# A change to a kernel

A Trainium2 kernel in raw Bass. Each change is traced through the code before it is run; then its result is given, and at the end why.

## The inputs

From the reference program:

~~~python
D_MODEL = 1024
BATCH = 1
SEQ = 256
DEPTH = 2
N_A_LAYERS = DEPTH // 2
N_B_LAYERS = DEPTH - N_A_LAYERS
POOL_WINDOWS = (2, 4, 8, 16)
N_POOL_GROUPS = len(POOL_WINDOWS)
POOL_GROUP = D_MODEL // N_POOL_GROUPS
HEAD_DIM = 128
N_HEADS = D_MODEL // HEAD_DIM
MOBA_BLOCK = 256
MOBA_TOPK = 3
Q_CHUNK = 64
D_FF = ((8 * D_MODEL // 3 + 255) // 256) * 256
ROPE_THETA = 10000.0
EPS = 1e-6
N_SUBLAYERS = 3
N_MOD = 3 * N_SUBLAYERS
MACARON_WEIGHT = 0.5
DEPTH_2 = 1
CHUNK = 64
Q_BLOCK = 128
SSM_WIDTH = 1024
SSM_GROUP = 16
SSM_GROUPS = SSM_WIDTH // SSM_GROUP
SSM_STATE = 64
DT_MIN = 1e-3
DT_MAX = 1e-1
MLA_HEADS = 16
QK_NOPE = 64
QK_ROPE = 32
V_HEAD = 64
Q_LORA = 256
KV_LORA = 256
MLA_WIDTH = MLA_HEADS * V_HEAD
ROPE_BASE = 10000.0
IN_SPLITS = (SSM_WIDTH, SSM_WIDTH, Q_LORA, KV_LORA, QK_ROPE, MLA_WIDTH, D_MODEL, D_MODEL)
IN_WIDTH = sum(IN_SPLITS)
_drawn_inputs = setup_inputs
def setup_inputs(seed=0):
    out = dict(first_inputs(seed))
    for name, value in second_inputs(seed + 1).items():
        if name != "x":
            out[name + "_2"] = value
    return out
def setup_inputs(seed=0):
    import zlib
    import numpy as np
    out = dict(_drawn_inputs(seed))
    spreads = {}
    factors = {'kv_norm': 5.585,
     'k_norm': 8.0,
     'q_norm': 8.0,
     'b_ada_2': 5.838,
     'g_pre_2': 8.0,
     'ssm_log_dt_2': 31.88,
     'ssm_a_re_2': 64.0,
     'ssm_a_im_2': 24.328,
     'ssm_b_re_2': 36.48,
     'ssm_b_im_2': 36.208,
     'ssm_c_re_2': 35.024,
     'ssm_c_im_2': 37.456,
     'b_glu_2': 64.0,
     'g_q_norm_2': 8.0,
     'g_kv_norm_2': 8.0,
     'g_post_2': 64.0}
    for name, (base, spread) in spreads.items():
        noise = np.random.default_rng([zlib.crc32(name.encode()), seed]).standard_normal(out[name].shape)
        drawn = base * np.exp(spread * noise) if base else spread * noise
        out[name] = __import__('jax').numpy.asarray(drawn.astype(out[name].dtype))
    for name, factor in factors.items():
        out[name] = (out[name] * factor).astype(out[name].dtype)
    return out
~~~

## The kernel

This version passes the check below. Parts that the changes do not touch are left out, as marked.

~~~python
from contextlib import ExitStack
import numpy as np
import concourse.bass as bass
from concourse import mybir
F32 = mybir.dt.float32
F32R = mybir.dt.float32r
I32 = mybir.dt.int32
ALU = mybir.AluOpType
ACT = mybir.ActivationFunctionType
AX = mybir.AxisListType.X
P = 128
D = 1024
KT = D // P
T = 256
FFN_TILES = 22
# ... lines 16 to 24 left out
UNIT, N_UNITS = {}, 0
for _name, _n in PHASES:
    UNIT[_name] = N_UNITS
    N_UNITS += _n
FFN_BASE = [UNIT[f"ffn{f}"] for f in range(4)]
# ... lines 30 to 33 left out
SEGMENTS = [[(1, "silu"), (3, "silu"), (1, "silu")]] * 2 + [[(1, "silu")] * 5] + [
    [(1, "silu"), (1, "c2"), (1, "c2"), (1, "c2"), (1, None)]]
G_FFN = [4, 16, 27, 38]
# ... lines 37 to 43 left out
TILE, OWNER = {}, []
for _name, _n, _who in TILES:
    TILE[_name] = len(OWNER)
# ... lines 47 to 80 left out
NCH = T // STEP
# ... lines 82 to 89 left out
def zm_tile(n):
# ... lines 91 to 100 stand in the diff
            return ctx.enter_context(nc.sbuf_tensor(name, shape, dt))
        def sem(name):
            return ctx.enter_context(nc.semaphore(name))
        land = sb("land", [P, LAND, WIDTH])
# ... lines 105 to 112 stand in the diff
        h_lo = sb("h_lo", [P, 2, T], F32R)
        vecs = sb("vecs", [P, NV])
        cons = sb("cons", [P, NC_])
        rh = sb("rh", [P, 2 * T])
# ... lines 117 to 119 left out
        coef = sb("coef", [P, 9, 32])
        mods = sb("mods", [P, N_MOD])
        eps_root = sb("eps_root", [P, 1])[:]
# ... lines 123 to 132 left out
        def region(kb, shape):
            return region_at(kb * 256, shape)
        rx = region(36, [T])
        g_land = region(0, [2, 4, D])
# ... lines 137 to 142 stand in the diff
        qT = region(64, [HEADS_1, T])
        t_kv = region(64, [KT, T])
        band = region(44, [4, BAND + P])
        pool_z = region(64, [2, D])
# ... lines 147 to 181 left out
        mrg = region(48, [KT, T])
# ... lines 183 to 194 stand in the diff
        a_dram = scratch("a_dram", (32, 2 * P))
# ... lines 196 to 201 left out
        lo_done = sem("lo_done")
        used = sem("used")
# ... lines 204 to 211 left out
        a_turned, a_copied, a_stored, a_in = sem("a_turned"), sem("a_copied"), sem("a_stored"), sem("a_in")
# ... lines 213 to 216 left out
        freed = {"d": sem("freed_d"), "a": sem("freed_a")}
        part_done = sem("part_done")
        x_upd = sem("x_upd")
        sq_sum = sem("sq_sum")
# ... lines 221 to 226 stand in the diff
        k_bank, k_out_a, k_out_d = sem("k_bank"), sem("k_out_a"), sem("k_out_d")
# ... lines 228 to 246 left out
        done_sem = {"used": used, "part": part_done}
# ... lines 248 to 250 left out
        def wait_freed(eng, o):
            who, n = freed_count(o)
            eng.wait_ge(freed[who], n)
        def vec(name, a=0, n=1):
            return vecs[:, VEC[name] + a:VEC[name] + a + n]
        def con(name, n):
            return cons[:, CON[name]:CON[name] + n]
        ident, ones = con("ident", P), con("ones", P)
        cos1, sin1 = con("cos1", T), con("sin1", T)
        STAGE = [(M_LAYER[0], 8 + M_LAYER[0], ("norm_g", 0)), (24, 32, ("norm_g", 8)), (48, 56, ("norm_g", 16)),
                 (M_KV, M_KV + 8, ("kv_norm", 0)), (88, 96, ("norm_g", 24)), (112, 120, ("norm_g", 32)),
                 (136, 144, ("norm_g", 40)), (M_2, M_2 + 8, ("g_pre", 0))]
        N_STAGES = len(STAGE)
        def wait_bank(eng, o):
            if o >= 2:
                who, n = freed_count(o - 2)
                eng.wait_ge(freed[who], n)
# ... lines 268 to 271 left out
        def split_hi(act, u, i=0):
            act.wait_ge(landed[u % LAND], i * (16 * 12 // LAND) + 16 * (u // LAND + 1))
            if u >= RING:
                act.wait_ge(used, i * 12 + (u - RING + 1))
            nc.scalar.copy(w_hi[:, u % RING], land[:, u % LAND]).then_inc(hi_done, 1)
        def split_lo(dve, u, i=0):
            dve.wait_ge(hi_done, i * 12 + (u + 1))
            nc.vector.tensor_tensor(w_lo[:, u % RING], land[:, u % LAND], w_hi[:, u % RING].bitcast(F32),
                                    ALU.subtract).then_inc(lo_done, 1)
        def products(pe, outs, pairs, start=True, stop=True, **kw):
            last = None
            for n, (lh, ll, rh, rl) in enumerate(pairs):
                first, end = start and n == 0, stop and n == len(pairs) - 1
                nc.tensor.matmul(outs, lh, rh, start=first, stop=False, **kw)
                nc.tensor.matmul(outs, lh, rl, start=False, stop=False, **kw)
                last = nc.tensor.matmul(outs, ll, rh, start=False, stop=end, **kw)
            return last
        def w_tile(u, a, n):
            return w_hi[:, u % RING, a:a + n], w_lo[:, u % RING, a:a + n]
# ... lines 291 to 443 left out
        def _(pe):
            def sum_squares(n):
                if n:
                    pe.wait_ge(rt_done, n)
                for k in range(KT):
                    pe.wait_ge(sq_done, KT * n + k + 1)
                    m = nc.tensor.matmul(nrm[:, 0:T], ones, t_buf[:, k], start=(k == 0), stop=(k == KT - 1))
                m.then_inc(nrm_done, 1)
            def keep_busy(n, rows=cos1):
                for _ in range(n):
                    nc.tensor.matmul(yT[7], ones, rows, start=True, stop=True)
# ... lines 455 to 463 left out
            def first_units(u, outs, hi, lo, before, fresh=(0, 1, 2), paired=True):
                def high(c, k):
                    lh, ll = w_tile(u + c, k * P, P)
                    nc.tensor.matmul(outs[c], lh, hi[:, k], start=(k == 0 and c in fresh), stop=False,
                                     skip_group_check=True)
                    nc.tensor.matmul(outs[c], ll, hi[:, k], start=False, stop=False, skip_group_check=True)
                pe.wait_ge(lo_done, u + (2 if paired else 1))
                for k in range(KT):
                    pe.wait_ge(xh_done, before + k + 1)
                    for c in range(2 if paired else 1):
                        high(c, k)
                for c in range(2 if paired else 1, 3):
                    pe.wait_ge(lo_done, u + c + 1)
                    for k in range(KT):
                        high(c, k)
                for c in range(3):
                    for k in range(KT):
                        if c == 0:
                            pe.wait_ge(xl_done, before + k + 1)
                        m = nc.tensor.matmul(outs[c], w_tile(u + c, k * P, P)[0], lo[:, k], start=False,
                                             stop=(k == KT - 1), skip_group_check=True)
                    m.then_inc(used, 1)
# ... lines 486 to 489 left out
            def late_columns(u, o, hi, lo, sem_, before, late=1):
                early = KT - late
                for c in range(2):
                    wait_bank(pe, o + c)
                    pe.wait_ge(lo_done, u + c + 1)
                    for k in range(early):
                        if c == 0:
                            pe.wait_ge(sem_, before + k + 1)
                        products(pe, tiles[:, (o + c) % 2, 0:T], [(*w_tile(u + c, k * P, P), hi[:, k], lo[:, k])],
                                 start=(k == 0), stop=False)
                for c in range(2):
                    for k in range(early, KT):
                        if c == 0:
                            pe.wait_ge(sem_, before + k + 1)
# ... lines 504 to 510 stand in the diff
            def up_unit(j, u, i, hi, lo):
                pe.wait_ge(lo_done, i * 12 + (u + 1))
                m = products(pe, tiles[:, j % 2, T:2 * T],
                             [(*w_tile(u, k * P, P), hi[:, k], lo[:, k]) for k in range(KT)])
                m.then_inc(used, 1)
            def out_unit(f, j, u, i, per):
                pe.wait_ge(lo_done, i * 12 + (u + 1))
# ... lines 518 to 524 stand in the diff
                m.then_inc(used, 1)
            def turn_keys(c, bank):
                pe.wait_ge(k_roped, 2)
                for h in range(2):
                    for tt in range(2):
# ... lines 530 to 535 stand in the diff
                wait_bank(pe, o0)
# ... lines 537 to 562 stand in the diff
                    if n0 + g:
                        pe.wait_ge(sm_done, n0 + g)
# ... lines 565 to 610 left out
            for q in range(2):
                u = UNIT["pool"] + q
                pe.wait_ge(lo_done, u + 1)
                for g in range(2):
                    k0 = 4 * q + 2 * g
                    pe.wait_ge(xl_done, KT * 1 + k0 + 2)
                    for tt in range(2):
                        rows = [(x_hi[:, k0 + k, tt * P:(tt + 1) * P], x_lo[:, k0 + k, tt * P:(tt + 1) * P],
# ... lines 619 to 623 left out
            for n in range(KT):
# ... lines 625 to 627 left out
                nc.tensor.matmul(tiles[:, o % 2, 0:BAND], pool_z[:, 0, n * P:(n + 1) * P], band[:, g, 0:BAND],
                                 start=True, stop=False, skip_group_check=True)
# ... lines 630 to 638 stand in the diff
                for k in range(KT):
                    u = UNIT["kv"] + KT * part + k
                    pe.wait_ge(lo_done, u + 1)
                    if part == 0:
                        pe.wait_ge(xl_done, KT * 3 + k + 1)
                    for tt in range(2):
                        rows = (x_hi[:, k, tt * P:(tt + 1) * P], x_lo[:, k, tt * P:(tt + 1) * P])
# ... lines 646 to 742 left out
            for h in range(3, HEADS_1):
# ... lines 744 to 746 left out
                o_rows(h - 3)
# ... lines 748 to 756 stand in the diff
                if f == 0:
# ... lines 758 to 882 left out
        def _(act):
            chain = [0]
            def link(ins):
                chain[0] += 1
                ins.then_inc(act_s, 1)
                act.wait_ge(act_s, chain[0])
# ... lines 889 to 891 left out
            def squares(n, ready, last_unit=None, beside=None):
                nc.scalar.activation(eps_root, con("eps", 1), ACT.Sqrt)
                for k in range(KT):
                    ready(k)
                    nc.scalar.square(t_buf[:, k], x[:, k]).then_inc(sq_done, 1)
                    if beside is not None and k < KT - 1:
                        split_hi(act, beside + k)
                act.wait_ge(nrm_done, n + 1)
                nc.scalar.activation(rx, nrm[:, 0:T], ACT.Sqrt, bias=con("eps", 1), scale=1.0 / D).then_inc(rt_done, 1)
                if last_unit is not None:
                    split_hi(act, last_unit)
                if beside is not None:
                    split_hi(act, beside + KT - 1)
            def norm_hi(stage):
# ... lines 906 to 914 stand in the diff
                    nd = OWNER[:TILE[f"ffn{f}"]].count("d")
                    if nd + j - 1 > 0:
                        act.wait_ge(freed["d"], i * per + (nd + j - 1))
                nc.scalar.activation(silu_b[:, j % 2], tiles[:, j % 2, 0:T], ACT.Silu).then_inc(silu_done, 1)
            def key_steps(part, m):
# ... lines 920 to 925 left out
                elif (part, m) == (1, 0):
                    nc.scalar.activation(q_r[:, 0], q_r[:, 0], ACT.Sqrt, bias=con("eps", 1),
                                         scale=1.0 / HEAD_DIM).then_inc(k_rooted, 1)
                elif part == 1 and m >= 2 or part == 2 and m < 2:
                    act.wait_ge(k_factor, 1)
                    n = 4 * (part - 1) + m - 2
                    for c, tt, head in cols[4 * n:4 * n + 4]:
                        nc.scalar.activation(k_raw[:, tt, head], k_raw[:, tt, head], ACT.Identity,
                                             scale=q_r[:, 0, c:c + 1]).then_inc(k_scaled, 1)
                elif (part, m) == (4, 2):
                    keys_out(0, nrm[:])
            def keys_out(c, bank):
                act.wait_ge(k_turn, c + 1)
                nc.scalar.copy(kT[:, 2 * c:2 * c + 2].rearrange("p h t -> p (h t)"), bank).then_inc(kT_done, 1)
            def ffn(f, pre):
                base = FFN_BASE[f]
# ... lines 942 to 961 stand in the diff
            def tile_of(name, n):
                return tiles[:, (TILE[name] + n) % 2, 0:T]
            def exps(n, g, ws, scale):
                sm, pt = ws[g % 2]
                act.wait_ge(mx_done, n + 1)
                for h in range(2):
                    for qt, cols in SEEN:
                        r = 2 * qt + h
                        nc.scalar.activation(sm[:, h, cols], sm[:, h, cols], ACT.Exp, bias=att_s[:, g % 2, 4 + r:5 + r],
                                             scale=scale, accum_out=att_s[:, g % 2, 8 + r:9 + r]).then_inc(ex_done, 1)
# ... lines 972 to 994 left out
            squares(1, lambda k: act.wait_ge(x_upd, k + 1))
            norm_hi(1)
            split_hi(act, UNIT["ffn1"] + 1)
            act.wait_ge(used, UNIT["pool"] + 1)
            for tt in range(2):
                nc.scalar.copy(pool_z[:, tt, 0:512], acc4[:, 2 * tt]).then_inc(pz_done, 1)
            act.wait_ge(used, UNIT["pool"] + 2)
# ... lines 1002 to 1010 stand in the diff
            for h in range(16):
                if h == 15:
                    act.wait_ge(xl_done, KT * 5)
                    for c in range(2):
                        act.wait_ge(k_bank, c + 1)
                        nc.scalar.copy(k_raw[:, 0, c * 512:(c + 1) * 512], acc4[:, c]).then_inc(k_out_a, 1)
# ... lines 1017 to 1080 left out
            for h in range(3, HEADS_1):
                probs_head(h)
                if h + 1 < HEADS_1:
                    exp_head(h + 1)
                out_hi(h)
# ... lines 1086 to 1094 stand in the diff
            act.wait_ge(k_done, 1)
            nc.scalar.copy(ksb.rearrange("p f m -> p (f m)"), acc4[:, 3]).then_inc(k_copied, 1)
# ... lines 1097 to 1219 left out
        def _(dve):
# ... lines 1221 to 1223 left out
            def link(ins):
                chain[0] += 1
                ins.then_inc(dve_s, 1)
                dve.wait_ge(dve_s, chain[0])
            def g_part(b, q, vector, i=0):
                rows = g_land[:, b % 2, q]
                dve.wait_ge(g_quarter[b % 2][q], i * 16 + 16 * (b // 2 + 1))
                V.scalar_tensor_tensor(out=rows, in0=rows, scalar=1.0, in1=c_rows[vector], op0=ALU.mult, op1=ALU.mult,
                                       accum_out=mods[:, bass.ds(i * 8 + (4 * b + q), 1)]).then_inc(g_done, 1)
            def g_block(b):
# ... lines 1234 to 1251 stand in the diff
                if isinstance(weight, float):
                    link(V.tensor_scalar(coef[:, stage, 16:24], coef[:, stage, 24:32], 1.0, weight, ALU.add, ALU.mult))
                else:
                    link(V.scalar_tensor_tensor(out=coef[:, stage, 16:24], in0=coef[:, stage, 24:32], scalar=1.0,
                                                in1=weight, op0=ALU.add, op1=ALU.mult))
            def norm_coef(stage):
                sh, sc, (gname, g0) = STAGE[stage]
                dve.wait_ge(g_done, 4 * blocks[0])
                link(V.tensor_tensor(coef[:, stage, 24:32], mods[:, sc:sc + 8], vec("bias", sc, 8), ALU.add))
                link(V.scalar_tensor_tensor(out=coef[:, stage, 0:8], in0=coef[:, stage, 24:32], scalar=1.0,
                                            in1=vec(gname, g0, 8), op0=ALU.add, op1=ALU.mult))
                V.tensor_tensor(coef[:, stage, 8:16], mods[:, sh:sh + 8], vec("bias", sh, 8),
                                ALU.add).then_inc(coef_done, 1)
                dve.wait_ge(coef_done, stage + 1)
            def root(n):
                dve.wait_ge(rt_done, n + 1)
                link(V.reciprocal(rx, rx))
            def norm_t(stage):
                for k in range(KT):
                    norm_tile(stage, k, t_buf)
                for k in range(KT):
                    norm_lo(stage, k, t_buf, x_hi, x_lo)
            def norm_tile(stage, k, t):
                V.scalar_tensor_tensor(out=t[:, k], in0=x[:, k], scalar=coef[:, stage, k:k + 1], in1=rx,
                                       op0=ALU.mult, op1=ALU.mult).then_inc(t_done, 1)
# ... lines 1277 to 1283 stand in the diff
                V.scalar_tensor_tensor(out=x[:, k], in0=src, scalar=coef[:, stage, 16 + k:17 + k], in1=x[:, k],
                                       op0=ALU.mult, op1=ALU.add).then_inc(signal, 1)
# ... lines 1286 to 1300 left out
            def out_part(n):
# ... lines 1302 to 1315 left out
                elif k:
                    V.tensor_tensor(ca[:, 1, :, k], ca_m[0][:, 1], ca_m[1][:, 0], ALU.subtract).then_inc(ca_done, 1)
                else:
# ... lines 1319 to 1328 stand in the diff
                    V.reciprocal(ssm_s[:, 12], ssm_s[:, 12]).then_inc(den_done, 1)
                j0 = 2
                for part, (reps, vector) in enumerate(SEGMENTS[f]):
                    if f == 3 and part == 1:
                        dve.wait_ge(g_done, 4 * b)
# ... lines 1334 to 1342 stand in the diff
                                    g_part(b + m // 2, 2 * (m % 2), vector, i)
                                if not vector:
# ... lines 1345 to 1351 stand in the diff
                                g_part(b + m // 2, 2 * (m % 2) + 1, vector, i)
# ... lines 1353 to 1364 stand in the diff
                for k in range(KT):
                    if k < KT - 2:
                        dve.wait_ge(y_bank, 3 * f + (3 if f == 3 else 0) + k // 2 + 1)
                    else:
                        dve.wait_ge(used, base + 66)
# ... lines 1370 to 1387 left out
            def rng(name, a, b):
                return range(UNIT[name] + a, UNIT[name] + b)
# ... lines 1390 to 1395 left out
            for k in range(0, KT, 2):
                for c in range(2):
                    norm_tile(1, k + c, t_buf)
                for c in range(2):
                    norm_lo(1, k + c, t_buf, x_hi, x_lo)
# ... lines 1401 to 1415 stand in the diff
                if k:
                    norm_lo(3, k - 1, t_buf, x_hi, x_lo)
            norm_lo(3, KT - 1, t_buf, x_hi, x_lo)
# ... lines 1419 to 1513 left out
            def out_lo(h):
                dve.wait_ge(ah_done, h + 1)
                V.tensor_tensor(a_lo[:, h], av_bank[:, 0:T], a_hi[:, h].bitcast(F32), ALU.subtract).then_inc(av1_lo, 1)
            root(4)
            norm_t(5)
# ... lines 1519 to 1524 stand in the diff
            q_rope(1)
# ... lines 1526 to 1555 left out
            for k in range(KT):
                if k < KT - 2:
                    dve.wait_ge(y_bank, 9 + k // 2 + 1)
                else:
# ... lines 1560 to 1568 stand in the diff
                for _ in range(n):
                    if next_unit[0] < N_UNITS:
                        split_lo(dve, next_unit[0])
                        next_unit[0] += 1
            def a_part(k, src, ah, signal):
                dve.wait_ge(ah_done, ah)
                V.tensor_tensor(a_lo[:, k], src, a_hi[:, k].bitcast(F32), ALU.subtract).then_inc(signal, 1)
# ... lines 1576 to 1580 left out
            link(V.tensor_tensor(coef[:, 8, 24:32], mods[:, 176:184], vec("bias", 176, 8), ALU.add))
# ... lines 1582 to 1727 left out
            dve.wait_ge(sq_done, KT * 7 + 1)
            for n in range(1, KT - 1):
                dve.wait_ge(sq_done, KT * 7 + n + 1)
                V.tensor_tensor(t_buf[:, 0], t_buf[:, 0], t_buf[:, n], ALU.add).then_inc(sq_sum, 1)
                dve.wait_ge(sq_sum, n)
            root(7)
# ... lines 1734 to 1740 stand in the diff
            chain = [0]
            G = nc.gpsimd
            def link(ins):
                chain[0] += 1
                ins.then_inc(pool_s, 1)
                pool.wait_ge(pool_s, chain[0])
# ... lines 1747 to 1852 left out
            for k in range(4):
                (cs, sn), z = rot_t[k % 2], ssm_z[k % 2]
                rows = lambda t: t.rearrange("p (j c) -> p j c", c=NCH)[:, :, 0:NCH - 1]
# ... lines 1856 to 1865 left out
def columns(w):
    k, n = w.shape
# ... lines 1868 to 1880 stand in the diff
def constants():
# ... lines 1882 to 1901 left out
    rows, t = np.arange(P)[:, None], np.arange(T)[None, :]
# ... lines 1903 to 1905 left out
        for part, (first, cols) in enumerate(((0, slice(0, BAND)), (P, slice(P, T)))):
# ... lines 1907 to 1914 left out
def kernel(**inp):
    import concourse.bacc as bacc
    from concourse.bass_utils import run_bass_kernel_spmd
# ... lines 1918 to 1930 stand in the diff
        turned(a["w_q_up_2"][0].reshape(2, P, 4, 4, QK_2)).transpose(2, 1, 0, 3, 4).reshape(4, P, -1),
# ... lines 1932 to 1946 left out
    bias = np.concatenate([a["ada_b"][0], a["kv_ada_b"], a["ada_b"][1], a["b_ada_2"][0]])
# ... lines 1948 to 1956 left out
    for c, part in enumerate(("re", "im")):
# ... lines 1958 to 1986 left out
~~~

## The check

Each version is built for the chip and then run in the instruction-level simulator with its race detector on. The run must end, and the outputs must be finite and agree with the reference within bounds. A version can fail by a data race, a semaphore race, a deadlock, NaN or inf, wrong values, a read of memory that it has not written, or a refusal by the build. The simulator fills memory that was never written with NaN and refuses most reads of bytes that still belong to an earlier tile.

## Change 1, to the kernel above

~~~diff
--- before.py
+++ after.py
@@ -91,10 +91,18 @@
     return TILE["att2+zm"] + 2 * n + 1
 def att2_tile(g):
     return TILE["att2+zm"] + 2 * g
-def g_unit(base, j):
-    return base + (2 * j if j < 2 else 3 * j - 1)
-def o_unit(base, j):
-    return base + (65 if j == FFN_TILES - 1 else 3 * j + 4)
+LATE = (1, 3)
+LATE_STAGE = {1: 2, 3: 6}
+def g_unit(f, j):
+    return FFN_BASE[f] + (2 * j if j < 2 else 3 * j - (2 if f in LATE else 1))
+def u_unit(f, j):
+    return FFN_BASE[f] + (2 * j + 1 if j < 2 else 3 * j)
+def o_unit(f, j):
+    if f in LATE:
+        return FFN_BASE[f] + (3 * j + 5 if j < FFN_TILES - 2 else 44 + j)
+    return FFN_BASE[f] + (65 if j == FFN_TILES - 1 else 3 * j + 4)
+def rows_before(stage):
+    return KT * sum(n not in LATE_STAGE.values() for n in range(stage))
 def build_program(nc, stream, gstream, c_rows_d, k_tab_d, vecs_d, cons_d, mask2_d, band_d, xin, pos_d, ssm_bw, ssm_bn, ssm_c, out):
     with ExitStack() as ctx:
         def sb(name, shape, dt=F32):
@@ -105,8 +113,10 @@
         w_hi = sb("w_hi", [P, RING, WIDTH], F32R)
         w_lo = sb("w_lo", [P, RING, WIDTH], F32R)
         x = sb("x", [P, KT, T])
-        x_hi = sb("x_hi", [P, KT, T], F32R)
-        x_lo = sb("x_lo", [P, KT, T], F32R)
+        xs_hi = sb("xs_hi", [P, KT, T + 2], F32R)
+        xs_lo = sb("xs_lo", [P, KT, T + 2], F32R)
+        x_hi, x_lo = xs_hi[:, :, 0:T], xs_lo[:, :, 0:T]
+        shift_s = sb("shift_s", [P, 2, 2])
         a_hi = sb("a_hi", [P, KT, T], F32R)
         a_lo = sb("a_lo", [P, KT, T], F32R)
         h_hi = sb("h_hi", [P, 2, T], F32R)
@@ -137,6 +147,8 @@
         c_rows = {"silu": region(78, [D]), "c2": region(32, [D])}
         silu_b = region(36, [2, T])
         hid = region(38, [2, T])
+        gate_up = region(36, [2, 2, T])
+        rx_late = rh[:, 0:T]
         kT = region(40, [HEADS_1, T])
         v1 = region(48, [2, D])
         t_buf = region(56, [KT, T])
@@ -183,12 +195,12 @@
         gs_t = region(16, [KT, T])
         o_raw = region(8, [KT, T])
         acc4 = ctx.enter_context(nc.psum_tensor("acc4", [P, 4, 512], F32))
-        tiles = ctx.enter_context(nc.psum_tensor("tiles", [P, 2, 512], F32))
-        nrm = ctx.enter_context(nc.psum_tensor("nrm", [P, 512], F32))
-        av_bank = ctx.enter_context(nc.psum_tensor("av_bank", [P, 512], F32))
+        quad = ctx.enter_context(nc.psum_tensor("quad", [P, 4, 512], F32))
+        tiles, nrm, av_bank = quad[:, 0:2], quad[:, 2], quad[:, 3]
         yT = [acc4[:, n // 2, (n % 2) * T:(n % 2 + 1) * T] for n in range(KT)]
         y_out = [nrm, av_bank]
         third = acc4[:, 0, 0:T]
+        late_sum = acc4[:, 3, 0:T]
         qacc = [acc4[:, h % 4, (h // 4) * T:(h // 4 + 1) * T] for h in range(HEADS_1)]
         def scratch(name, shape):
             return nc.dram_tensor(name, shape, F32, kind="Internal").ap()
@@ -221,6 +233,8 @@
         sq_done, nrm_done, rt_done = sem("sq_done"), sem("nrm_done"), sem("rt_done")
         t_done, xh_done, xl_done = sem("t_done"), sem("xh_done"), sem("xl_done")
         silu_done, hh_done, h_done = sem("silu_done"), sem("hh_done"), sem("h_done")
+        shift_cols, sq_pair, scaled_done, late_hh = sem("shift_cols"), sem("sq_pair"), sem("scaled_done"), sem("late_hh")
+        shifts_out = sem("shifts_out")
         dve_s, act_s, pool_s = sem("dve_s"), sem("act_s"), sem("pool_s")
         csilu_done, ang_done, sin_done = sem("csilu_done"), sem("ang_done"), sem("sin_done")
         v_bank, v_out_a, v_out_d = sem("v_bank"), sem("v_out_a"), sem("v_out_d")
@@ -504,7 +518,7 @@
                         m = products(pe, tiles[:, (o + c) % 2, 0:T],
                                      [(*w_tile(u + c, k * P, P), hi[:, k], lo[:, k])], start=False, stop=(k == KT - 1))
                     m.then_inc(used, 1)
-            def gate_unit(base, j, u, i, hi, lo):
+            def gate_unit(j, u, i, hi, lo):
                 pe.wait_ge(lo_done, i * 12 + (u + 1))
                 m = products(pe, tiles[:, j % 2, 0:T], [(*w_tile(u, k * P, P), hi[:, k], lo[:, k]) for k in range(KT)])
                 m.then_inc(used, 1)
@@ -518,7 +532,7 @@
                 pe.wait_ge(h_done, i * per + (FFN_TILES * f + j + 1))
                 for n in range(KT):
                     m = products(pe, yT[n], [(*w_tile(u, n * P, P), h_hi[:, j % 2], h_lo[:, j % 2])],
-                                 start=(j == 0 and per == 0 and n % 2 == 0),
+                                 start=(j == 0 and n % 2 == 0),
                                  stop=(j == FFN_TILES - 1 and per == 0), skip_group_check=True)
                     if j == FFN_TILES - 1 and n % 2 and n < KT - 1:
                         m.then_inc(y_bank, 1)
@@ -530,6 +544,36 @@
                         col, head = (2 * h + tt) * P, 2 * c + h
                         m = nc.tensor.transpose(bank[:, col:col + P], k_raw[:, tt, head * P:(head + 1) * P], ident)
                 m.then_inc(k_turn, 1)
+            def late_unit(bank, u, i):
+                pe.wait_ge(lo_done, i * 12 + (u + 1))
+                m = products(pe, quad[:, bank, 0:T + 2],
+                             [(*w_tile(u, k * P, P), xs_hi[:, k], xs_lo[:, k]) for k in range(KT)])
+                m.then_inc(used, 1)
+            def ffn_late(f, stage):
+                base, o0, e = FFN_BASE[f], TILE[f"ffn{f}"], LATE.index(f)
+                nd = OWNER[:o0].count("d")
+                wait_bank(pe, o0)
+                wait_bank(pe, o0 + 1)
+                pe.wait_ge(shift_cols, 2 * (e + 1))
+                first_units(base, [quad[:, b, 0:T + 2] for b in range(3)], xs_hi, xs_lo, KT * stage)
+                for k in range(0, KT, 2):
+                    pe.wait_ge(sq_pair, 4 * e + k // 2 + 1)
+                    m = nc.tensor.matmul(late_sum, ones, t_buf[:, k], start=(k == 0), stop=(k == KT - 2))
+                m.then_inc(nrm_done, 1)
+                late_unit(3, base + 3, 0)
+                j0 = 2
+                for part, (reps, _) in enumerate(SEGMENTS[f]):
+                    with pe.Fori(0, reps) as i:
+                        for m in range(4):
+                            j = j0 + m
+                            pe.wait_ge(silu_done, i * 4 + (FFN_TILES * f + j - 1))
+                            late_unit(2 * (j % 2), g_unit(f, j), i)
+                            out_unit(f, j - 2, o_unit(f, j - 2), i, 4)
+                            pe.wait_ge(freed["d"], i * 4 + (nd + j - 1))
+                            late_unit(2 * (j % 2) + 1, u_unit(f, j), i)
+                    j0 += 4 * reps
+                for j in range(FFN_TILES - 2, FFN_TILES):
+                    out_unit(f, j, o_unit(f, j), 0, 0)
             def ffn(f, stage, hi=x_hi, lo=x_lo):
                 base, o0 = FFN_BASE[f], TILE[f"ffn{f}"]
                 nd = OWNER[:o0].count("d")
@@ -537,26 +581,26 @@
                 wait_bank(pe, o0 + 1)
                 first_units(base, [tiles[:, 0, 0:T], tiles[:, 0, T:2 * T], tiles[:, 1, 0:T]], hi, lo, KT * stage,
                             fresh=(0, 2), paired=(f > 0))
-                up_unit(1, g_unit(base, 1) + 1, 0, hi, lo)
+                up_unit(1, u_unit(f, 1), 0, hi, lo)
                 if f == 2:
                     pe.wait_ge(k_out_a, 2)
                     pe.wait_ge(k_out_d, 2)
-                out_unit(f, 0, o_unit(base, 0), 0, 0)
+                out_unit(f, 0, o_unit(f, 0), 0, 0)
                 j0 = 2
                 for part, (reps, _) in enumerate(SEGMENTS[f]):
                     with pe.Fori(0, reps) as i:
                         for m in range(4):
                             j = j0 + m
-                            u = g_unit(base, j)
+                            u = g_unit(f, j)
                             pe.wait_ge(freed["d"], i * 4 + (nd + j - 1))
-                            gate_unit(base, j, u, i, hi, lo)
+                            gate_unit(j, u, i, hi, lo)
                             up_unit(j, u + 1, i, hi, lo)
                             out_unit(f, j - 1, u + 2, i, 4)
                             if f == 2 and (part, m) == (4, 1):
                                 pe.wait_ge(a_copied, 1)
                                 turn_keys(0, nrm[:])
                     j0 += 4 * reps
-                out_unit(f, FFN_TILES - 1, o_unit(base, FFN_TILES - 1), 0, 0)
+                out_unit(f, FFN_TILES - 1, o_unit(f, FFN_TILES - 1), 0, 0)
             def attention(n0, groups, tile, qq, kk, vv, parts, vdim, ws, ready, beside, between):
                 def scores(g):
                     ready(g)
@@ -630,9 +674,7 @@
                 m = nc.tensor.matmul(tiles[:, o % 2, P:T], pool_z[:, 1, n * P:(n + 1) * P], band[:, g, BAND:],
                                      start=False, stop=True, skip_group_check=True)
                 m.then_inc(part_done, 1)
-            sum_squares(2)
-            keep_busy(7)
-            ffn(1, 2)
+            ffn_late(1, 2)
             sum_squares(3)
             keep_busy(7)
             for part, bank_done in enumerate((v_bank, k_bank)):
@@ -748,9 +790,7 @@
                 values1(h)
             for h in range(HEADS_1 - 3, HEADS_1):
                 o_rows(h)
-            sum_squares(5)
-            keep_busy(7)
-            ffn(3, 6)
+            ffn_late(3, 6)
             sum_squares(6)
             keep_busy(3)
             def lag_step(f):
@@ -906,9 +946,60 @@
                 for k in range(KT):
                     norm_hi_tile(stage, k, t_buf, x_hi)
             def norm_hi_tile(stage, k, t, hi):
-                act.wait_ge(t_done, KT * stage + k + 1)
+                act.wait_ge(t_done, rows_before(stage) + k + 1)
                 nc.scalar.activation(hi[:, k], t[:, k], ACT.Identity,
                                      bias=coef[:, stage, 8 + k:9 + k]).then_inc(xh_done, 1)
+            def late_rows(stage, n, ready, unit, before=None):
+                nc.scalar.activation(eps_root, con("eps", 1), ACT.Sqrt)
+                for k in range(KT):
+                    ready(k)
+                    nc.scalar.activation(x_hi[:, k], x[:, k], ACT.Identity,
+                                         scale=coef[:, stage, k:k + 1]).then_inc(xh_done, 1)
+                for k in range(KT):
+                    nc.scalar.square(t_buf[:, k], x[:, k]).then_inc(sq_done, 1)
+                split_hi(act, unit)
+                if before is not None:
+                    before()
+                act.wait_ge(nrm_done, n + 1)
+                nc.scalar.activation(rx_late, late_sum, ACT.Sqrt, bias=con("eps", 1), scale=1.0 / D).then_inc(rt_done, 1)
+                nc.scalar.activation(eps_root, con("eps", 1), ACT.Silu)
+            def late_shifts(f, j, i, per, a=0, n=2):
+                act.wait_ge(used, i * 3 * per + ((u_unit(f, j) if a + n > 1 else g_unit(f, j)) + 1))
+                b = 2 * (j % 2) + a
+                nc.scalar.copy(shift_s[:, j % 2, a:a + n], quad[:, b:b + n, T]).then_inc(shifts_out, 1)
+            def late_silu(f, j, i, per):
+                act.wait_ge(shifts_out, i * per + ((FFN_TILES + 1) * LATE.index(f) + j + 1))
+                act.wait_ge(scaled_done, i * per + (FFN_TILES * LATE.index(f) + j + 1))
+                nc.scalar.activation(gate_up[:, j % 2, 0], gate_up[:, j % 2, 0], ACT.Silu,
+                                     bias=shift_s[:, j % 2, 0:1]).then_inc(silu_done, 1)
+            def late_hi(f, j, i, per):
+                nd = OWNER[:TILE[f"ffn{f}"]].count("d")
+                act.wait_ge(freed["d"], i * per + (nd + j + 1))
+                act.wait_ge(used, i * 3 * per + (FFN_BASE[f] + 3 * j))
+                nc.scalar.copy(h_hi[:, j % 2], gate_up[:, j % 2, 1]).then_inc(late_hh, 1)
+            def ffn_late(f):
+                base = FFN_BASE[f]
+                j0 = 2
+                for part, (reps, _) in enumerate(SEGMENTS[f]):
+                    with act.Fori(0, reps) as i:
+                        for m in range(4):
+                            j = j0 + m
+                            split_hi(act, g_unit(f, j), i)
+                            late_shifts(f, j - 2, i, 4)
+                            late_silu(f, j - 2, i, 4)
+                            split_hi(act, o_unit(f, j - 2), i)
+                            late_hi(f, j - 2, i, 4)
+                            split_hi(act, u_unit(f, j), i)
+                    j0 += 4 * reps
+                split_hi(act, base + 64)
+                late_shifts(f, FFN_TILES - 2, 0, 0)
+                late_silu(f, FFN_TILES - 2, 0, 0)
+                late_hi(f, FFN_TILES - 2, 0, 0)
+                late_shifts(f, FFN_TILES - 1, 0, 0, 0, 1)
+                late_silu(f, FFN_TILES - 1, 0, 0)
+                split_hi(act, base + 65)
+                late_shifts(f, FFN_TILES - 1, 0, 0, 1, 1)
+                late_hi(f, FFN_TILES - 1, 0, 0)
             def silu_step(f, j, u, i, per):
                 act.wait_ge(used, i * 12 + (u + 1))
                 if j >= 2 or per:
@@ -942,20 +1033,20 @@
                 for s in range(pre, 4):
                     split_hi(act, base + s)
                 split_hi(act, base + 4)
-                silu_step(f, 0, base + 1, 0, 0)
+                silu_step(f, 0, u_unit(f, 0), 0, 0)
                 j0 = 2
                 for part, (reps, _) in enumerate(SEGMENTS[f]):
                     with act.Fori(0, reps) as i:
                         for m in range(4):
-                            u = g_unit(base, j0 + m)
+                            u = g_unit(f, j0 + m)
                             for s in range(3):
                                 split_hi(act, u + s, i)
-                            silu_step(f, j0 + m - 1, g_unit(base, j0 + m - 1) + 1, i, 4)
+                            silu_step(f, j0 + m - 1, u_unit(f, j0 + m - 1), i, 4)
                             if f == 2:
                                 key_steps(part, m)
                     j0 += 4 * reps
-                split_hi(act, o_unit(base, 21))
-                silu_step(f, 21, g_unit(base, 21) + 1, 0, 0)
+                split_hi(act, o_unit(f, 21))
+                silu_step(f, 21, u_unit(f, 21), 0, 0)
             def evacuate(o, src, dst, func=ACT.Copy, **kw):
                 wait_tile(act, o)
                 nc.scalar.activation(dst, src, func, **kw).then_inc(freed["a"], 1)
@@ -1002,9 +1093,8 @@
             for tt in range(2):
                 nc.scalar.copy(pool_z[:, tt, 512:D], acc4[:, 2 * tt + 1]).then_inc(pz_done, 1)
             split_hi(act, UNIT["ffn1"] + 2)
-            squares(2, lambda k: wait_freed(act, TILE["pool"] + k))
-            norm_hi(2)
-            ffn(1, 3)
+            late_rows(2, 2, lambda k: wait_freed(act, TILE["pool"] + k), UNIT["ffn1"] + 3)
+            ffn_late(1)
             split("kv", 0, 3)
             squares(3, lambda k: act.wait_ge(x_upd, KT + k + 1), UNIT["kv"] + 3)
             norm_hi(3)
@@ -1086,9 +1176,9 @@
                 if h < 7:
                     split_hi(act, UNIT["o"] + h + 1)
             split("ffn3", 0, 3)
-            squares(5, lambda k: act.wait_ge(x_upd, 3 * KT + k + 1), UNIT["ffn3"] + 3)
-            norm_hi(6)
-            ffn(3, 4)
+            late_rows(6, 5, lambda k: act.wait_ge(x_upd, 3 * KT + k + 1), UNIT["ffn3"] + 3,
+                      lambda: act.wait_ge(a_stored, 16 * 2))
+            ffn_late(3)
             split("lat", 0, 3)
             squares(6, lambda k: act.wait_ge(x_upd, 4 * KT + k + 1), UNIT["lat"] + 3)
             norm_hi(7)
@@ -1234,18 +1324,59 @@
                 for q in range(4):
                     g_part(b, q, "silu")
             def hidden(f, j, i, per):
-                base, nd = FFN_BASE[f], OWNER[:TILE[f"ffn{f}"]].count("d")
-                J = FFN_TILES * f + j
+                nd = OWNER[:TILE[f"ffn{f}"]].count("d")
+                J, plain = FFN_TILES * f + j, FFN_TILES * sum(n not in LATE for n in range(f)) + j
                 dve.wait_ge(silu_done, i * per + (J + 1))
                 V.tensor_tensor(hid[:, j % 2], silu_b[:, j % 2], tiles[:, j % 2, T:2 * T],
                                 ALU.mult).then_inc(freed["d"], 1)
                 dve.wait_ge(freed["d"], i * per + (nd + j + 1))
                 if j >= 2 or per:
-                    dve.wait_ge(used, i * 12 + (base + 3 * (j - 2) + 4 + 1))
+                    dve.wait_ge(used, i * 12 + (FFN_BASE[f] + 3 * (j - 2) + 4 + 1))
                 V.tensor_copy(h_hi[:, j % 2], hid[:, j % 2]).then_inc(hh_done, 1)
-                dve.wait_ge(hh_done, i * per + (J + 1))
+                dve.wait_ge(hh_done, i * per + (plain + 1))
                 V.tensor_tensor(h_lo[:, j % 2], hid[:, j % 2], h_hi[:, j % 2].bitcast(F32),
                                 ALU.subtract).then_inc(h_done, 1)
+            def late_scale(f, j, i, per):
+                dve.wait_ge(used, i * 3 * per + (u_unit(f, j) + 1))
+                b = 2 * (j % 2)
+                V.tensor_tensor(gate_up[:, j % 2], quad[:, b:b + 2, 0:T], rx_late.unsqueeze(1).to_broadcast([P, 2, T]),
+                                ALU.mult).then_inc(scaled_done, 1)
+            def late_gate(f, j):
+                dve.wait_ge(used, g_unit(f, j) + 1)
+                V.tensor_tensor(gate_up[:, j % 2, 0], quad[:, 2 * (j % 2), 0:T], rx_late, ALU.mult).then_inc(scaled_done, 1)
+            def late_up(f, j):
+                dve.wait_ge(used, u_unit(f, j) + 1)
+                link(V.tensor_tensor(gate_up[:, j % 2, 1], quad[:, 2 * (j % 2) + 1, 0:T], rx_late, ALU.mult))
+            def late_hidden(f, j, i, per):
+                nd = OWNER[:TILE[f"ffn{f}"]].count("d")
+                dve.wait_ge(silu_done, i * per + (FFN_TILES * f + j + 1))
+                if j == FFN_TILES - 1:
+                    dve.wait_ge(shifts_out, (FFN_TILES + 1) * (LATE.index(f) + 1))
+                V.scalar_tensor_tensor(out=gate_up[:, j % 2, 1], in0=gate_up[:, j % 2, 1],
+                                       scalar=shift_s[:, j % 2, 1:2], in1=gate_up[:, j % 2, 0],
+                                       op0=ALU.add, op1=ALU.mult).then_inc(freed["d"], 1)
+            def late_lo(f, j, i, per):
+                dve.wait_ge(late_hh, i * per + (FFN_TILES * LATE.index(f) + j + 1))
+                V.tensor_tensor(h_lo[:, j % 2], gate_up[:, j % 2, 1], h_hi[:, j % 2].bitcast(F32),
+                                ALU.subtract).then_inc(h_done, 1)
+            def late_shift(stage, e):
+                sh = coef[:, stage, 8:16].unsqueeze(2).to_broadcast([P, KT, 2])
+                V.tensor_copy(xs_hi[:, :, T:T + 2], sh).then_inc(shift_cols, 1)
+                dve.wait_ge(shift_cols, 2 * e + 1)
+                V.tensor_tensor(xs_lo[:, :, T:T + 2], sh, xs_hi[:, :, T:T + 2].bitcast(F32),
+                                ALU.subtract).then_inc(shift_cols, 1)
+            def late_rows(stage, n, e, unit):
+                for k in range(KT):
+                    dve.wait_ge(xh_done, KT * stage + k + 1)
+                    V.scalar_tensor_tensor(out=x_lo[:, k], in0=x[:, k], scalar=coef[:, stage, k:k + 1],
+                                           in1=x_hi[:, k].bitcast(F32), op0=ALU.mult,
+                                           op1=ALU.subtract).then_inc(xl_done, 1)
+                for k in range(0, KT, 2):
+                    dve.wait_ge(sq_done, KT * n + k + 2)
+                    V.tensor_tensor(t_buf[:, k], t_buf[:, k], t_buf[:, k + 1], ALU.add).then_inc(sq_pair, 1)
+                split_lo(dve, unit)
+                dve.wait_ge(rt_done, n + 1)
+                link(V.reciprocal(rx_late, rx_late))
             def gate_coef(stage, col, weight):
                 dve.wait_ge(g_done, 4 * blocks[0])
                 link(V.tensor_tensor(coef[:, stage, 24:32], mods[:, col:col + 8], vec("bias", col, 8), ALU.add))
@@ -1277,7 +1408,7 @@
             def norm_lo(stage, k, t, hi, lo):
                 n = stage
                 dve.wait_ge(xh_done, KT * n + k + 1)
-                dve.wait_ge(t_done, KT * n + k + 1)
+                dve.wait_ge(t_done, rows_before(stage) + k + 1)
                 V.scalar_tensor_tensor(out=lo[:, k], in0=t[:, k], scalar=coef[:, stage, 8 + k:9 + k],
                                        in1=hi[:, k].bitcast(F32), op0=ALU.add, op1=ALU.subtract).then_inc(xl_done, 1)
             def update(k, src, stage, signal):
@@ -1319,10 +1450,11 @@
                     V.scalar_tensor_tensor(out=ca[:, 1, :, 0], in0=ca_m[1][:, 0], scalar=-1.0, in1=ca_m[0][:, 1],
                                            op0=ALU.mult, op1=ALU.subtract).then_inc(ca_done, 1)
             def ffn(f, stage, pre, gate_col, ahead_units, next_stage):
-                base, b = FFN_BASE[f], G_FFN[f]
-                for s in range(pre, 5):
-                    split_lo(dve, base + s)
-                hidden(f, 0, 0, 0)
+                base, b, late = FFN_BASE[f], G_FFN[f], f in LATE
+                if not late:
+                    for s in range(pre, 5):
+                        split_lo(dve, base + s)
+                    hidden(f, 0, 0, 0)
                 b += G_FIRST[f]
                 if f == 0:
                     dve.wait_ge(den_done, 1)
@@ -1334,9 +1466,15 @@
                         dve.wait_ge(c2_row_in, 16)
                     with dve.Fori(0, reps) as i:
                         for m in range(4):
-                            j, u = j0 + m, g_unit(base, j0 + m)
+                            j, u = j0 + m, g_unit(f, j0 + m)
                             for s in range(3):
                                 split_lo(dve, u + s, i)
+                                if late and s == 0:
+                                    late_scale(f, j - 2, i, 4)
+                                if late and s == 1:
+                                    late_hidden(f, j - 2, i, 4)
+                                if late and s == 2:
+                                    late_lo(f, j - 2, i, 4)
                                 if G_FIRST[f] and part == 0 and m < 2 and s != 1:
                                     g_part(b - 1, 2 * m + s // 2, vector)
                                 if vector and s == 1:
@@ -1345,7 +1483,8 @@
                                     power_part(3 * m + s)
                                 if f == 3 and part and 3 * m + s in OUT_AT:
                                     out_part(5 * (part - 1) + OUT_AT.index(3 * m + s))
-                            hidden(f, j - 1, i, 4)
+                            if not late:
+                                hidden(f, j - 1, i, 4)
                             if f == 2:
                                 key_steps(part, m)
                             if vector:
@@ -1353,12 +1492,24 @@
                     j0 += 4 * reps
                     b += 2 * reps if vector else 0
                 blocks[0] = b
-                split_lo(dve, o_unit(base, 21))
+                if late:
+                    j = FFN_TILES - 2
+                    split_lo(dve, o_unit(f, j))
+                    late_scale(f, j, 0, 0)
+                    late_hidden(f, j, 0, 0)
+                    late_gate(f, j + 1)
+                    late_lo(f, j, 0, 0)
+                split_lo(dve, o_unit(f, 21))
                 if f == 0:
                     dve.wait_ge(base_done, 1)
                     for q in range(2):
                         g_part(G_POOL, q, "silu")
-                hidden(f, 21, 0, 0)
+                if late:
+                    late_up(f, 21)
+                    late_hidden(f, 21, 0, 0)
+                    late_lo(f, 21, 0, 0)
+                else:
+                    hidden(f, 21, 0, 0)
                 for u in ahead_units[:2]:
                     split_lo(dve, u)
                 gate_coef(stage, gate_col, 0.5)
@@ -1401,15 +1552,15 @@
             gate_coef(1, 40, vec("pool_scale", 0, 8))
             g_part(G_POOL, 3, "silu")
             blocks[0] += 1
+            norm_coef(2)
+            late_shift(2, 0)
+            split_lo(dve, UNIT["ffn1"] + 1)
             for k in range(KT):
                 wait_tile(dve, TILE["pool"] + k)
                 update(k, tiles[:, k % 2, 0:T], 1, freed["d"])
-            split_lo(dve, UNIT["ffn1"] + 1)
-            norm_coef(2)
             split_lo(dve, UNIT["ffn1"] + 2)
-            root(2)
-            norm_t(2)
-            ffn(1, 2, 3, 64, rng("kv", 0, 3), 3)
+            late_rows(2, 2, 0, UNIT["ffn1"] + 3)
+            ffn(1, 2, 4, 64, rng("kv", 0, 3), 3)
             root(3)
             for k in range(KT):
                 norm_tile(3, k, t_buf)
@@ -1519,6 +1670,7 @@
             split_lo(dve, UNIT["q"] + 3)
             gate_coef(5, 128, 1.0)
             norm_coef(6)
+            late_shift(6, 1)
             split_lo(dve, UNIT["q"] + 4)
             q_rope(0)
             split_lo(dve, UNIT["q"] + 5)
@@ -1560,9 +1712,7 @@
                     dve.wait_ge(used, UNIT["o"] + HEADS_1)
                 update(k, yT[k], 5, x_upd)
             split_lo(dve, UNIT["ffn3"] + 2)
-            root(5)
-            norm_t(6)
-            split_lo(dve, UNIT["ffn3"] + 3)
+            late_rows(6, 5, 1, UNIT["ffn3"] + 3)
             ffn(3, 6, 4, 152, rng("lat", 0, 3), 7)
             next_unit = [UNIT["lat"] + 4]
             def ahead(n=1):
@@ -1734,7 +1884,7 @@
             for n, (a, b) in enumerate(LAST):
                 V.tensor_tensor(o_raw[:, a:b], o_raw[:, a:b], rx.unsqueeze(1).to_broadcast([P, b - a, T]),
                                 ALU.mult).then_inc(t_done, 1)
-                dve.wait_ge(t_done, KT * N_STAGES + n + 1)
+                dve.wait_ge(t_done, rows_before(N_STAGES) + n + 1)
                 V.tensor_tensor(x[:, a:b], x[:, a:b], o_raw[:, a:b], ALU.add).then_inc(fin_done, 1)
         @block.gpsimd
         def _(pool):
@@ -1868,13 +2018,13 @@
     return w.reshape(k // P, P, n // P, P).transpose(2, 1, 0, 3).reshape(n // P, P, -1)
 def turned(w):
     return np.concatenate([w, w[..., -16:], w[..., -32:-16]], axis=-1)
-def ffn_units(w_in, w_out):
+def ffn_units(f, w_in, w_out):
     gate_up, rows = columns(w_in), w_out.reshape(FFN_TILES, P, D)
     out = np.empty((66, P, WIDTH), w_in.dtype)
     for j in range(FFN_TILES):
-        out[g_unit(0, j)] = gate_up[j]
-        out[g_unit(0, j) + 1] = gate_up[FFN_TILES + j]
-        out[o_unit(0, j)] = rows[j]
+        out[g_unit(f, j) - FFN_BASE[f]] = gate_up[j]
+        out[u_unit(f, j) - FFN_BASE[f]] = gate_up[FFN_TILES + j]
+        out[o_unit(f, j) - FFN_BASE[f]] = rows[j]
     return out
 def tiled(v):
     return np.asarray(v).reshape(-1, P).T
@@ -1918,13 +2068,13 @@
     a = {name: np.asarray(v) for name, v in inp.items()}
     w_in2 = a["w_in_2"][0]
     parts = [
-        ffn_units(a["ffn_w_in"][0, 0], a["ffn_w_out"][0, 0]),
+        ffn_units(0, a["ffn_w_in"][0, 0], a["ffn_w_out"][0, 0]),
         a["pool_w"][0].reshape(2, 2, 2, P, 256).transpose(0, 3, 1, 2, 4).reshape(2, P, WIDTH),
-        ffn_units(a["ffn_w_in"][0, 1], a["ffn_w_out"][0, 1]),
+        ffn_units(1, a["ffn_w_in"][0, 1], a["ffn_w_out"][0, 1]),
         a["w_kv"][:, D:].reshape(KT, P, D), a["w_kv"][:, :D].reshape(KT, P, D),
-        ffn_units(a["ffn_w_in"][1, 0], a["ffn_w_out"][1, 0]),
+        ffn_units(2, a["ffn_w_in"][1, 0], a["ffn_w_out"][1, 0]),
         columns(a["w_q"][0]), a["w_o"][0].reshape(KT, P, D),
-        ffn_units(a["ffn_w_in"][1, 1], a["ffn_w_out"][1, 1]),
+        ffn_units(3, a["ffn_w_in"][1, 1], a["ffn_w_out"][1, 1]),
         columns(w_in2[:, 2048:2560]),
         np.pad(turned(w_in2[:, 2560:2592]), ((0, 0), (64, 0))).reshape(KT, P, P).transpose(1, 0, 2).reshape(1, P, -1),
         columns(w_in2[:, 0:768]),
~~~

### Trace

1. Hunks in order.
- `g_unit/u_unit/o_unit/rows_before`: weight unit order for f=1,3 and t_done totals.
- Buffers: x_hi/x_lo become slices of [P,KT,T+2] tensors; new shift_s, gate_up (region 36), rx_late (rh). PSUM tiles/nrm/av_bank become slices of quad; late_sum is acc4 bank 3. Six new semaphores.
- PE: out_unit start flag, late_unit, ffn_late, and calls for f=1,3.
- ACT: late_rows, late_shifts, late_silu, late_hi, ffn_late.
- DVE: hidden's hh_done base, late_* helpers, ffn branches, norm_coef(2) moved up, late_shift calls.
- Final t_done wait; host packing by unit functions.

2. Unit map for late f. Gates: 0,2,4,7,...,61. Ups: 1,3,6,9,...,63. Outs: 5,8,...,62 (j=19), then 64, 65. Together they cover 0..65 once. `ffn_units` packs with the same functions. PE consumes 0,1,2 (first_units), 3, then g(j), out(j-2), u(j) = 4,5,6 up to 61,62,63, then 64,65. ACT and DVE split in that order, so landed, hi, lo and used counts agree.

3. Fori arithmetic: are the irregular units 0..3 met with i>0? At i=1 in part 0, `u_unit(f,0)+1+12` would be base+14, but tile 4 needs base+13. Both late SEGMENTS start with reps=1, so i stays 0. Part 1 of f=1 starts at j=6 with reps=3, where every step is 12 units per 4 tiles; middle trip i=1, j=10, tile 8: u=24, formula 12+12. Last tiles 18,19 use outs 59,62. Closed.

4. PSUM banks. acc4 has 4 banks and quad 4: eight, as before. A late output is 258 fp32 = 1032 bytes, inside 2 KiB. Tile j uses banks 2*(j%2) and +1. `pe.wait_ge(silu_done, ... j-1)` before g(j) means tile j-2's silu is done. That silu waits on scaled_done and shifts_out, so both PSUM reads of that pair have ended. For j=21, freed>=nd+20 gates u(21), again tile 19. First use of banks 2 and 3 at f=1 follows the stage 1 Sqrt; in f=3 the printed o-projection chain puts out_lo's av_bank reads before x_upd and so before xh_done.

5. late_sum shares a bank with yT[6], yT[7]. f=1: pool_z copies read acc4 before the pool tiles whose freed counts gate late_rows. f=3: x_upd counts cover updates 6 and 7. Its reader is ACT Sqrt, then rt_done, then late_scale; out_unit(0) needs h_done of tile 0, which follows. out_unit(0) is now in the loop with per=4; the changed `start=(j == 0 and n % 2 == 0)` still clears each bank once. Plain FFNs call j=0 only outside the loop, so they are unchanged.

6. Row preparation. xh_done and xl_done still grow by 8 per stage; `KT*stage` holds. For n=2, sq_done waits are 18,20,22,24: both squares of each pair. sq_pair is 1..4 for e=0 and 5..8 for e=1, and PE asks the same. nrm_done and rt_done reach n+1. ACT's coef scale is ready at f=1, since norm_coef(2) now precedes the updates that raise the freed counts; at f=3 norm_coef(6) precedes them too. x_lo computes x*coef - x_hi, with x ordered through xh_done.

7. Shift columns. tensor_copy writes xs_hi cols 256:258 as F32R; shift_cols reaches 1, then the lo write reaches 2; for e=1, waits 3 and 4. PE waits 2*(e+1). Other readers use 0:T. The e=1 write follows all f=1 products. Each new column is written before being read.

8. Loop trip j=2, m=0. ACT: split 4, shifts 0 (used base+2), silu 0, split 5, late_hi 0, split 6. DVE: split_lo 4, scale 0, split_lo 5, hidden 0, split_lo 6, lo 0. PE: g(2) needs silu 0; out(0) needs h_done; u(2) needs freed. ACT reaches split 5 without any event later than silu 0. RING is left out; first_units already needs three resident units, and with three, split 5 needs unit 2 used, split 6 unit 3, split 8 out(0), each already reachable. No cycle appears.

9. Reuse of slots. shift_s[j%2] is rewritten after used covers u(j), and u(j) waited for hidden(j-2), its DVE reader. h_hi: late_hi waits base+3j, which is o_unit(j-2)+1 (j=20: 60; j=21: 63). gate_up is rewritten after u(j), after out(j-2), after h_done of j-2, so late_hi and late_lo have read it. late_hidden reads the up half written by late_scale on DVE; the silu_done wait carries scaled_done, so this same-engine read-after-write has a semaphore.

10. Tail. DVE: split 64, scale 20, hidden 20, gate 21, lo 20, split 65, up 21, hidden 21, lo 21. ACT: split 64, shifts/silu/hi 20, gate shift 21, silu 21, split 65, up shift 21, hi 21. silu 21 needs scaled_done 22, given by late_gate before DVE waits for hi of 65. shifts_out is 23 per late FFN: 21 pair copies plus 2. hidden 21 waits for 23 or 46. `late_up` is linked. late_gate reads bank 2 while PE writes bank 3. No cycle.

11. Counts elsewhere. hh_done: f=2 uses plain=22+j, and only f=0 raised it earlier. silu_done, h_done and freed still rise by 22 in each late FFN. t_done: rows_before(3)=16, rows_before(7)=40, rows_before(8)=48, matching skipped stages 2 and 6.

12. Do ACT and DVE meet in one bank? `late_shifts` reads quad column T and `late_scale` columns 0:T, both waiting only for used. Nothing orders the two reads. The Trainium skill's PSUM page says even read against read in one bank and quadrant collides on hardware. As a data race there is no write: each reads finished data and PE waits for both. The check runs in the simulator; whether it counts two reads is not printed. This stays a real risk, open.

13. Memory aliases. gate_up is 4 KiB at region 36, exactly old silu_b plus hid, ending at kT's 40. rx shares 36, hence rx_late in rh. For f=3, the a_stored wait guards rh; the other rh users are left out, so f=1's use cannot be closed. SBUF growth is 144 bytes; no total can be formed. rx_late is linked before late_scale.

14. Mathematics: rx*(W·coef·x) plus W·shift, silu with the first shift as bias, then (up+shift)*silu. This equals the old form. The late_scale operand mix (one PSUM, one SBUF input) is legal, and the shift copies read fp32 PSUM.

15. Weighing. No printed line gives a deadlock, wrong count or unwritten read. The riskiest new access is the DVE late_scale read of quad against PE's next write of that pair; PE's `silu_done` wait closes it. The read-read overlap of step 12 and the unseen rh users remain as race risks. The forecast is a pass, with a race as the main alternative.

Verdict before the run: it passes the check (chance of passing: 70 in 100).

### Result

The version failed with a data race.

~~~text
PsumBankConflict: PSUM bank conflict (core 0): DVE READ(quad) and the earlier Activation READ(quad) both use PSUM bank 4, partitions 0-31, and nothing orders them: the earlier instruction is Activation instruction #159 and engine DVE is only synchronized with Activation instructions through #158.
Prior Instruction I-11903 : ACT TensorCopy wait:S[used]>=70 out=[dt.float32@shift_s_set:[[4, 128], [1, 2]]] in=[dt.float32@quad_set+256:[[2048, 128], [512, 2]]]  update:S[shifts_out]++1
Current Instruction I-14574 : DVE TensorTensor wait:S[used]>=70 out=[dt.float32@arena_set+9216:[[23936, 128], [1, 512]]] in=[dt.float32@quad_set:[[2048, 128], [512, 2], [1, 256]], dt.float32@rh_set:[[512, 128], [0, 2], [1, 256]]] op=AluOpType.mult  update:S[scaled_done]++1
Prior Instruction Traceback:
  File 
~~~

## Trying a fix

Step 12 found this fault: ACT `late_shifts` (#159) and DVE `late_scale` both read bank 4, the first bank of `quad`, behind `used>=70` only. DVE must wait for `shifts_out`; `late_gate` and `late_up` share the slip. The printed traceback is cut.

~~~diff
--- before.py
+++ after.py
@@ -1339,4 +1339,5 @@
             def late_scale(f, j, i, per):
                 dve.wait_ge(used, i * 3 * per + (u_unit(f, j) + 1))
+                dve.wait_ge(shifts_out, i * per + ((FFN_TILES + 1) * LATE.index(f) + j + 1))
                 b = 2 * (j % 2)
                 V.tensor_tensor(gate_up[:, j % 2], quad[:, b:b + 2, 0:T], rx_late.unsqueeze(1).to_broadcast([P, 2, T]),
@@ -1344,7 +1345,9 @@
             def late_gate(f, j):
                 dve.wait_ge(used, g_unit(f, j) + 1)
+                dve.wait_ge(shifts_out, (FFN_TILES + 1) * LATE.index(f) + j + 1)
                 V.tensor_tensor(gate_up[:, j % 2, 0], quad[:, 2 * (j % 2), 0:T], rx_late, ALU.mult).then_inc(scaled_done, 1)
             def late_up(f, j):
                 dve.wait_ge(used, u_unit(f, j) + 1)
+                dve.wait_ge(shifts_out, (FFN_TILES + 1) * LATE.index(f) + j + 2)
                 link(V.tensor_tensor(gate_up[:, j % 2, 1], quad[:, 2 * (j % 2) + 1, 0:T], rx_late, ALU.mult))
             def late_hidden(f, j, i, per):
~~~

Each DVE read now follows the ACT copy from its bank; the next ACT copy there follows `scaled_done`. The counts are 1 to 21 for pairs, 22 for the last gate, 23 for its up half, plus 23 in the second late FFN. ACT makes each copy without needing the DVE read that waits for it, so no cycle forms. The left-out users of `rh` and `nrm` could still show a hidden second fault. Chance of passing: 73 in 100.

The patched version passed the check.

The failing run named one pair; with the three `shifts_out` waits the simulator refuses none, and no chip ran it. It is a cure: a DVE read may no longer overlap ACT's copy from its bank, nor come before it. The `late_gate` and `late_up` hunks were not tested alone. One forecast clause is too wide: "the next ACT copy there follows `scaled_done`" fails for `late_up`, which raises no `scaled_done`; there `freed["d"]` carries the order.

## Why change 1 failed

The deciding rule is on the Trainium skill's PSUM page: two engines may not access one bank and 32-partition quadrant at once, reads and disjoint columns included. Before the change DVE's `hidden` waited for `silu_done`, so ACT's read of the bank had ended. A chip would likely be harmed (not run): the page measures `PSUM_COLLISION` and wrong read data for ScalarE against VectorE reads.

The trace in hindsight. Step 12 argued "As a data race there is no write" and left the matter open because "whether it counts two reads is not printed". The rule it had just cited includes reads against reads, and the simulator enforced it. Step 15 then demoted this certain lack of order to a side risk and named a different access as riskiest.

Step 10 missed the same fault in the tail. It compared `late_gate` only with PE, although ACT's single-column copy `late_shifts(f, FFN_TILES - 1, 0, 0, 0, 1)` reads the same bank on the same `used` value; `late_up` and the last copy likewise. The patched version orders both pairs.

Step 9's claim that gate_up is rewritten after u(j) fails for `late_gate`, which in the failing version waited only for g(21). Its gate half was last read by `late_hidden` of tile 19, and DVE's later wait on `late_hh` shows that read to be finished. The same step's claim that shift_s is rewritten after `used` covers u(j) fails for the first copy of tile 21, which also waited only for g(21). That copy writes only the gate column, whose last reader was tile 19's silu, and PE waited for that silu before g(21).

Step 1 counts six new semaphores. The diff adds five: `shift_cols`, `sq_pair`, `scaled_done`, `late_hh` and `shifts_out`.

To carry over. When a change lets two of TensorE, ScalarE and VectorE access one PSUM bank and 32-partition quadrant, check that a wait, or a chain of waits, puts one access after the other's completion. Disjoint columns or two reads do not excuse it, and a wait that both readers make on the same matmul does not order the readers against each other.
